# A change to a kernel

A Trainium2 kernel in raw Bass. Each change is traced through the code before it is run; then its result is given, and at the end why.

## The inputs

From the reference program:

~~~python
D_MODEL = 1024
BATCH = 1
SEQ = 128
DEPTH = 1
DEC_BATCH = 1
DEC_SEQ = 1024
PAST_LEN = 128
GRID_W = 64
GLA_HEADS = 4
GLA_KEY = D_MODEL // 2
GLA_VAL = D_MODEL
GLA_DK = GLA_KEY // GLA_HEADS
GLA_DV = GLA_VAL // GLA_HEADS
GATE_RANK = 16
GLA_TAU = 16.0
GLA_CHUNK = 64
S5_WIDTH = D_MODEL
S5_GROUP = 16
S5_GROUPS = S5_WIDTH // S5_GROUP
S5_STATE = 64
S5_CHUNK = 128
LRU_WIDTH = 3 * D_MODEL // 2
LRU_BLOCK = 128
LRU_BLOCKS = LRU_WIDTH // LRU_BLOCK
LRU_CONV = 4
LRU_C = 8.0
MLP_HIDDEN = 4 * D_MODEL
ALPHA = (2.0 * DEPTH) ** 0.25
BETA = (8.0 * DEPTH) ** -0.25
IN_WIDTHS = (GLA_KEY, GLA_KEY, GLA_VAL, GLA_VAL, 2 * GATE_RANK, S5_WIDTH, LRU_WIDTH, LRU_WIDTH, 3 * D_MODEL)
IN_COLS = sum(IN_WIDTHS)
kernel_name = "hybrid_gla_s5_rglru_flow_step"
F32 = jnp.float32
~~~

The reference program's inputs, by name, type and shape:

~~~text
x_prompt: float32 [1, 128, 1024]
x_sample: float32 [1, 1024, 1024]
state_gla: float32 [1, 1, 2, 4, 128, 256]
state_s5_re: float32 [1, 1, 2, 64, 64]
state_s5_im: float32 [1, 1, 2, 64, 64]
state_lru: float32 [1, 1, 2, 1536]
c: float32 [1, 1024]
c_ctx: float32 [1024]
w_ada: float32 [1, 1024, 6144]
b_ada: float32 [1, 6144]
w_in: float32 [1, 1024, 10272]
gla_w_gate: float32 [1, 2, 16, 512]
gla_b_gate: float32 [1, 2, 512]
gla_norm_g: float32 [1, 1024]
s5_lam_re: float32 [1, 2, 64, 64]
s5_lam_im: float32 [1, 2, 64, 64]
s5_log_step: float32 [1, 2, 64]
s5_b_re: float32 [1, 64, 64, 16]
s5_b_im: float32 [1, 64, 64, 16]
s5_c_re: float32 [1, 64, 16, 64]
s5_c_im: float32 [1, 64, 16, 64]
s5_d: float32 [1, 1024]
s5_w_glu: float32 [1, 1024, 1024]
lru_conv_w: float32 [1, 4, 1536]
lru_conv_b: float32 [1, 1536]
lru_w_a: float32 [1, 2, 12, 128, 128]
lru_b_a: float32 [1, 2, 1536]
lru_w_i: float32 [1, 2, 12, 128, 128]
lru_b_i: float32 [1, 2, 1536]
lru_lam: float32 [1, 2, 1536]
w_br_gla: float32 [1, 1024, 1024]
w_br_s5: float32 [1, 1024, 1024]
w_br_lru: float32 [1, 1536, 1024]
w_out: float32 [1, 1024, 1024]
ln1_g: float32 [1, 1024]
ln1_b: float32 [1, 1024]
ln2_g: float32 [1, 1024]
ln2_b: float32 [1, 1024]
w_mlp_in: float32 [1, 1024, 4096]
w_mlp_out: float32 [1, 4096, 1024]
~~~

## The kernel

This version passes the check below. Parts that the changes do not touch are left out, as marked.

~~~python
from contextlib import ExitStack
import numpy as np
import concourse.bass as bass
from concourse import mybir
F32 = mybir.dt.float32
F32R = mybir.dt.float32r
I32 = mybir.dt.int32
ALU = mybir.AluOpType
ACT = mybir.ActivationFunctionType
P = 128
D = 1024
KD = D // P
# ... lines 13 to 15 left out
NB = 3
BW = T // NB
# ... lines 18 to 21 left out
HEADS = 4
# ... lines 23 to 26 left out
GCH = 64
NPAIR = T // P
# ... lines 29 to 53 left out
    def __init__(self, eng, sem, i=0, per=0):
        self.eng, self.sem, self.base, self.per, self.n = eng, sem, i * per, per, 0
# ... lines 56 to 73 left out
class Core:
    def __init__(self, nc, ctx, dram):
        self.nc, self.ctx, self.dram = nc, ctx, dram
# ... lines 77 to 80 left out
    def sem(self, name):
        self.sems.append(self.nc.alloc_semaphore(name=f"stage{self.stage}_{name}"))
        return self.sems[-1]
# ... lines 84 to 87 left out
class Stream:
    def __init__(self, core, ctx, name, raw_width=UW):
# ... lines 90 to 94 left out
        self.lo = [ctx.enter_context(nc.sbuf_tensor(f"{name}_lo{s}", [P, UW], F32R)) for s in range(2)]
# ... lines 96 to 105 left out
    def load(self, sync, u, par, src, width=UW):
        sync.wait_ge(self.split_done, u + 1)
        sync.dma_start(self.raw[par][:, 0:width], src).then_inc(self.raw_in[par], 16)
# ... lines 109 to 146 left out
def modulate_and_lru(core, hhi, hlo, mod):
    nc, dram = core.nc, core.dram
    with ExitStack() as ctx:
# ... lines 150 to 152 left out
        def sem(name):
            return core.sem(name)
        NSR, NSC = 4, 5
# ... lines 156 to 188 left out
        at = [sb(f"at{d}", [P, T]) for d in range(2)]
# ... lines 190 to 208 left out
        NLATE = 6 * KD - NMOD1
        LATE_BANK = (3, 4, 7)
        with nc.Block() as block:
# ... lines 212 to 240 left out
                def store_y(i):
                    sync.wait_ge(y_done, i + 1)
                    sync.dma_start(dram["y_lru"][i + 1], y[:]).then_inc(y_out, 16)
# ... lines 244 to 313 left out
                def band(u, b, out, a=NLATE):
                    cols = slice(b * BW, (b + 1) * BW)
                    if a < NLATE:
                        part = late(a)
                    if b == 0:
                        pe.wait_ge(S.split_done, u + 3)
                    for k in range(KD):
                        w = slice(k * P, (k + 1) * P)
                        for n, (wts, r) in enumerate(((S.hi, hhi), (S.hi, hlo), (S.lo, hhi))):
                            mm = pe.matmul(out, wts[u % 2][:, w], r[:, k, cols],
                                           start=(k == 0 and n == 0), stop=(k == KD - 1 and n == 2))
                        if a < NLATE:
                            ins = pe.matmul(part[k][0], part[k][1], part[k][2], start=(k == 0), stop=(k == KD - 1))
                    if a < NLATE:
                        ins.then_inc(ada_used, 1)
                    return mm
# ... lines 330 to 487 left out
            def _(dve):
# ... lines 489 to 553 left out
                def modulation():
# ... lines 555 to 574 left out
                    for n in range(NB * KD + 1):
                        if n < NB * KD:
# ... lines 577 to 581 left out
                            for c, x0, x1 in parts:
                                ins = dve.tensor_scalar(h[n % 4][:, x0 - lo:x1 - lo], x[:, k, x0:x1], mod[:, KD + k, c:c + 1],
# ... lines 584 to 615 left out
def gla(core, hhi, hlo):
    nc, dram = core.nc, core.dram
    with ExitStack() as ctx:
# ... lines 619 to 621 left out
        def sem(name):
            return core.sem(name)
# ... lines 624 to 632 left out
        vt = sb("vt", [P, NPAIR, DV])
# ... lines 634 to 640 left out
        ident = sb("ident", [P, P])
        ones = sb("ones", [P, P])
        run = sb("run", [P, T], mybir.dt.bfloat16)
        kep = [sb(f"kep{s}", [P, BW]) for s in range(2)]
        osum = sb("osum", [P, BW])
        osq = [sb(f"osq{s}", [P, 2, BW]) for s in range(2)]
        scale = sb("gla_scale", [P, BW])
# ... lines 648 to 716 stand in the diff
            d, n = STEPS[s]
            if c == 0 and n == 0:
                return None
            if c == 0 and STEPS[s - 1][1] == 0:
                return cached[d]
            return state[(2 * s + c) % 6]
        def end_state(s, c):
            d, n = STEPS[s]
# ... lines 725 to 735 left out
        with nc.Block() as block:
            @block.sync
            def _(sync):
                sync.sem_inc(S.split_done, 2)
                def load(u):
                    S.load(sync, u, u % 2, dram["gla_units"][u])
                def load_cached(h):
                    if h:
                        sync.wait_ge(o_mm, NSTEP * (h - 1) + NPAIR + 2)
                    for d in range(2):
                        sync.dma_start(cached[d][:], dram["state_gla"][HEADS * d + h]).then_inc(state_in, 16)
# ... lines 747 to 755 stand in the diff
                load(1)
                sync.dma_start(keep[:], dram["keep"]).then_inc(small_in, 16)
                sync.dma_start(ident[:], dram["ident"]).then_inc(small_in, 16)
                load_cached(0)
# ... lines 760 to 782 stand in the diff
            def _(pool):
                pool.memset(ones[:], 1.0 / DV).then_inc(const_done, 1)
                pool.memset(eps[:], 1e-5).then_inc(const_done, 1)
                for d in range(2):
                    for s in range(2):
                        pool.memset(probs[d][s][:], 0.0).then_inc(const_done, 1)
                for u in range(len(UNITS)):
                    S.split_lo(pool, u, u % 2)
            @block.tensor
            def _(pe):
                def band(n):
                    u, b = divmod(n, NB)
                    if b == 0:
                        pe.wait_ge(S.split_done, u + 3)
                    if n >= 2:
                        pe.wait_ge(band_free, n - 1)
                    out = core.bank[n % 2][:, 0:BW]
                    cols = slice(b * BW, (b + 1) * BW)
                    for kk in range(KD):
                        w = slice(kk * P, (kk + 1) * P)
                        for x, (wts, r) in enumerate(((S.hi, hhi), (S.hi, hlo), (S.lo, hhi))):
                            mm = pe.matmul(out, wts[u % 2][:, w], r[:, kk, cols],
                                           start=(kk == 0 and x == 0), stop=(kk == KD - 1 and x == 2))
                    mm.then_inc(band_mm, 1)
                def item(key):
                    kind, h, d, x = key
                    n = ITEM[key]
                    if n >= 2:
                        on_dve, count = FREED[n - 2]
                        pe.wait_ge(free_dve if on_dve else free_act, count)
                    out = core.bank[6 + n % 2]
                    cols = slice(x * BW, (x + 1) * BW)
                    if kind == "gate":
                        mm = pe.matmul(out[:, 0:BW], wgate[32 * d:32 * d + RANK, h, :], glr[32 * d:32 * d + RANK, cols],
# ... lines 817 to 836 stand in the diff
                    d, n = STEPS[s]
                    cols = slice(n * P, (n + 1) * P)
                    if g >= 2:
                        pe.wait_ge(st_done, g - 1)
# ... lines 841 to 849 stand in the diff
                        if end_state(s, c) is None:
                            continue
                        half = c if d == 0 else 1 - c
                        rows = slice(GCH * half, GCH * half + GCH)
                        mm = pe.matmul(update_psum(s, c), kt[d][rows, n, :], vt[rows, n, :], start=True, stop=True)
                    mm.then_inc(sc_mm, 1)
                def outputs(h, s):
                    g = NSTEP * h + s
# ... lines 858 to 862 left out
                    for w in range(2):
                        out = out_psum(s)[:, w * P:(w + 1) * P]
                        vc = slice(w * P, (w + 1) * P)
                        mm = pe.matmul(out, vt[:, n, vc], probs[d][s % 2][:], start=True, stop=not inter)
                        for c in inter:
                            half = c if d == 0 else 1 - c
                            t0 = n * P + half * GCH
                            mm = pe.matmul(out[:, half * GCH:(half + 1) * GCH], start_state(s, c)[:, vc],
                                           qd[d][:, t0:t0 + GCH], start=False, stop=(c == inter[-1]))
                    mm.then_inc(o_mm, 1)
                pe.wait_ge(const_done, 6)
                for n in range(NB):
                    band(n)
                pe.wait_ge(band_free, NB)
                pe.wait_ge(small_in, 64)
                for key in PRE_GATES:
                    item(key)
                for n in range(NB, 4 * NB):
# ... lines 881 to 909 stand in the diff
                def unit_hi(u):
                    if u < len(UNITS):
# ... lines 912 to 914 left out
                def evac_band(n):
                    u, b = divmod(n, NB)
                    kind, h, w = UNITS[u]
                    cols = slice(b * BW, (b + 1) * BW)
                    src = core.bank[n % 2][:, 0:BW]
                    act.wait_ge(band_mm, n + 1)
                    if kind == "glr":
# ... lines 922 to 936 stand in the diff
                            act.wait_ge(rm_done, m - 1)
                        ins = act.activation(rr[m % 2][:], src, ACT.Silu)
                    ins.then_inc(band_free, 1)
                    if b == NB - 1:
                        unit_hi(u + 2)
                def evac_item(key):
                    kind, h, d, x = key
# ... lines 944 to 947 left out
                    if kind == "gate":
                        if h and x == 0:
                            act.wait_ge(o_mm, NSTEP * (h - 1) + NPAIR * (d + 1))
                        ins = act.activation(qd[d][:, x * BW:(x + 1) * BW], src[:, 0:BW], ACT.Identity,
                                             bias=params[:, h, d:d + 1])
                    elif kind == "key":
# ... lines 954 to 956 left out
                        ins = act.activation(kt[d][:, NB * y:NB * y + NB, :],
                                             src[:, 0:BW].rearrange("p (n m) -> p n m", n=NB), ACT.Copy)
                    elif kind == "var":
                        if NB * h + x:
                            act.wait_ge(gm_done, NB * h + x)
                        st(act.activation(scale[:], src[:, 0:BW], ACT.Ln, bias=eps[:, 0:1]))
                        act.sem_inc(free_act, 1)
# ... lines 964 to 973 stand in the diff
                    act.wait_ge(free_act, FREED[ITEM["gate", h, d, NB - 1]][1])
                    st(act.activation(ki[d][:], qd[d][:], ACT.Abs))
                    st(act.activation(ki[d][:], ki[d][:], ACT.Exp, scale=-1.0))
                    act.activation(ki[d][:], ki[d][:], ACT.Ln, bias=1.0).then_inc(ln_done, 1)
                def decays(h, d):
                    act.wait_ge(cum_done, 2 * h + d + 1)
                    st(act.activation(qd[d][:], ki[d][:], ACT.Exp, scale=1.0 / GLA_TAU))
                    act.activation(ki[d][:], ki[d][:], ACT.Exp, scale=-1.0 / GLA_TAU).then_inc(ec_done, 1)
                def square(h, b):
                    act.wait_ge(sub_done, NB * h + b + 1)
# ... lines 984 to 990 stand in the diff
                act.wait_ge(small_in, 64)
                for n in range(NB):
                    evac_band(n)
                for key in PRE_GATES:
                    evac_item(key)
                log_gates(0, 0)
                for n in range(NB, 3 * NB):
                    evac_band(n)
                decays(0, 0)
                for n in range(3 * NB, 4 * NB):
# ... lines 1001 to 1035 stand in the diff
                def forget(h, d):
                    dve.wait_ge(ln_done, 2 * h + d + 1)
                    st(dve.scalar_tensor_tensor(qd[d][:], qd[d][:], 0.0, ki[d][:], ALU.min, ALU.subtract))
                def accumulate(h, d):
                    a, c = qd[d][:], ki[d][:]
                    if d:
                        a, c = rev(a), rev(c)
                    dve.tensor_tensor_scan(c, run[:], a, 0.0, ALU.mult, ALU.add).then_inc(cum_done, 1)
                def keys(h, d):
                    dve.wait_ge(band_free, NB * UNITS.index(("k", h, 0)) + NB)
                    dve.wait_ge(ec_done, 2 * h + d + 1)
# ... lines 1047 to 1052 stand in the diff
                        g, y = divmod(m - 2, NB)
# ... lines 1054 to 1060 stand in the diff
                def queries(h, d):
                    dve.tensor_tensor(qd[d][:], q[:], qd[d][:], ALU.mult).then_inc(gated, 1)
# ... lines 1063 to 1070 stand in the diff
                        dve.tensor_copy(ov, psum).then_inc(o_done, 1)
                    else:
                        dve.tensor_tensor(ov, ov, psum, ALU.add).then_inc(o_done, 1)
                def advance(h, s):
                    g = NSTEP * h + s
                    d, n = STEPS[s]
# ... lines 1077 to 1082 left out
                    for c in range(2):
# ... lines 1084 to 1090 left out
                        if src is None:
# ... lines 1092 to 1094 left out
                                                        update_psum(s, c), ALU.mult, ALU.add))
                    st.sync()
                    dve.sem_inc(st_done, 1)
# ... lines 1098 to 1107 stand in the diff
                    ov = band_of(h, b)
                    dve.tensor_tensor(osum[:], ov[:, 0], ov[:, 1], ALU.add).then_inc(os_done, 1)
                def centre(h, b):
                    key = ("mean", h, 0, b)
                    dve.wait_ge(item_mm, ITEM[key] + 1)
                    mean = item_bank(key)[:, 0:BW].unsqueeze(1).to_broadcast([P, 2, BW])
                    ins = dve.tensor_tensor(band_of(h, b), band_of(h, b), mean, ALU.subtract)
                    ins.then_inc(free_dve, 1)
                    dve.wait_ge(free_dve, FREED[ITEM[key]][1])
# ... lines 1117 to 1140 stand in the diff
                dve.wait_ge(const_done, 6)
                forget(0, 0)
                accumulate(0, 0)
                keys(0, 0)
                ended(0, 0, 0)
                ended(0, 0, 1)
                queries(0, 0)
                ended(0, 0, 2)
                for h in range(HEADS):
                    for s in range(NSTEP):
                        advance(h, s)
                        if s:
# ... lines 1153 to 1209 stand in the diff
KW = SCH * S5I
def s5_and_gates(core, hhi, hlo):
    nc, dram = core.nc, core.dram
    with ExitStack() as ctx:
# ... lines 1214 to 1216 left out
        def sem(name):
            return core.sem(name)
        H1, H2 = slice(0, S5P), slice(S5P, P)
        UNITS_U, UNITS_G = KD, 3 * KD
        UNITS = UNITS_U + UNITS_G
        BANDS_U = NB * UNITS_U
        LEAD = 12
        LAST = NBT
# ... lines 1225 to 1235 left out
        ident = sb("s5_ident", [P, P])
        gate = [sb(f"gate{s}", [P, T]) for s in range(2)]
        up = [g[:].rearrange("p (s c) -> p s c", s=SCH) for g in gate]
        with ExitStack() as early:
# ... lines 1240 to 1248 left out
            sq = tmp_sb("phsq", [P, 2, GROUPS])
# ... lines 1250 to 1285 left out
        tab_in, y_out = [tab_in0, tab_in1], [y_out0, y_out1]
# ... lines 1287 to 1461 left out
                def band(n):
                    u, b = divmod(n, NB)
                    par = u % 2
                    if b == 0:
                        pe.wait_ge(S.split_done, u + 3)
                    if n >= 2:
                        pe.wait_ge(band_free, n - 1)
                    out = core.bank[n % 2][:, 0:BW]
                    cols = slice(b * BW, (b + 1) * BW)
                    for k in range(KD):
                        w = slice(k * P, (k + 1) * P)
                        for x, (wts, r) in enumerate(((S.hi, hhi), (S.hi, hlo), (S.lo, hhi))):
                            mm = pe.matmul(out, wts[par][:, w], r[:, k, cols],
                                           start=(k == 0 and x == 0), stop=(k == KD - 1 and x == 2))
                    mm.then_inc(band_done, 1)
                def item(k):
                    if k >= 2:
                        pe.wait_ge(item_free, k - 1)
                    return core.bank[2 + k % 2]
# ... lines 1481 to 1885 left out
def merge(core, mod, x1, xsum):
    nc, dram = core.nc, core.dram
    with ExitStack() as ctx:
# ... lines 1889 to 1891 left out
        def sem(name):
            return core.sem(name)
        USED0 = 9
        GLU, LRU, GLA_, S5_, OUT = range(5)
        ORDER = [list(range(8)), [8, 9, 10, 11, 0, 1, 2, 3, 4, 5, 6, 7], [8, 9, 10, 11, 0, 1, 2, 3],
# ... lines 1897 to 1911 left out
        y_out = [sem(f"y_out{s}") for s in range(2)]
# ... lines 1913 to 1929 left out
        def fill_act(act, n, src=None, slot=None, f=None):
# ... lines 1931 to 1944 left out
        def fill_dve(dve, n, src=None, slot=None, f=None):
# ... lines 1946 to 2150 left out
def layer_norm(core, x, xsum, gain, bias, name, store=None):
    nc, dram = core.nc, core.dram
# ... lines 2153 to 2156 left out
        def sem(n):
            return core.sem(f"{name}_{n}")
        ones = sb("ones", [P, P])
        eps = sb("eps", [P, 1])
        g, be = sb("g", [P, KD]), sb("b", [P, KD])
        sq = [sb(f"sq{b}", [P, KD, BW]) for b in range(NB)]
        qs = [sb(f"qs{b}", [P, BW]) for b in range(NB)]
        sd = [sb(f"sd{b}", [P, BW]) for b in range(NB)]
        const_done, g_in, mean_mm, cent_done, sq_done, qs_done, var_mm, sd_done, norm_done, dve_s, out_done, y_out = (
            sem(n) for n in ("const_done", "g_in", "mean_mm", "cent_done", "sq_done", "qs_done", "var_mm", "sd_done", "norm_done", "dve_s",
                             "out_done", "y_out"))
# ... lines 2168 to 2224 left out
    nc, dram = core.nc, core.dram
# ... lines 2226 to 2229 left out
        def sem(name):
            return core.sem(name)
# ... lines 2232 to 2239 left out
        sq = sb("mlp_sq", [P, BW])
# ... lines 2241 to 2367 left out
def build(nc, dram):
    with ExitStack() as ctx:
        core = Core(nc, ctx, dram)
        mod = ctx.enter_context(nc.sbuf_tensor("mod", [P, 6 * KD, 2], F32))
# ... lines 2372 to 2377 left out
        x1 = ctx.enter_context(nc.sbuf_tensor("x1", [P, KD, T], F32))
# ... lines 2379 to 2398 left out
def layout(a):
    f = {n: np.asarray(v) for n, v in a.items()}
    cols = np.cumsum((0, 512, 512, 1024, 1024, 32, 1024, 1536, 1536, 3072))
# ... lines 2402 to 2421 left out
    pad = np.zeros((D, P), np.float32)
    pad[:, 0:RANK], pad[:, 32:32 + RANK] = glr[:, 0:RANK], glr[:, RANK:]
    uq, uk, uv, ur = (units(m, slice(None)) for m in (q, k, v, r))
# ... lines 2425 to 2434 stand in the diff
    out["gla_wgate"] = wgate
    prm = np.concatenate([f["gla_b_gate"][0].reshape(2, HEADS, P),
                          f["gla_norm_g"][0].reshape(HEADS, 2, P).transpose(1, 0, 2)], axis=0)
    out["gla_params"] = np.ascontiguousarray(prm.transpose(2, 1, 0))
    out["s5_units"] = np.concatenate([units(u, slice(None)), ug])
    out["s5_lam"] = np.ascontiguousarray(np.stack([f["s5_lam_re"][0], f["s5_lam_im"][0]]).transpose(0, 1, 3, 2)).reshape(2, P, GROUPS)
# ... lines 2441 to 2449 left out
    order = [LBLK - HG + k for k in range(HG)] + list(range(LBLK - HG))
# ... lines 2451 to 2469 left out
def kernel(**inputs):
# ... lines 2471 to 2473 left out
    arrays, dram = {}, {}
    for name, a in layout(inputs).items():
        arrays[f"in_{name}"] = a
        dram[name] = nc.dram_tensor(f"in_{name}", a.shape, mybir.dt.from_np(a.dtype), kind="ExternalInput").ap()
    for name, shape in SCRATCH.items():
        dram[name] = nc.dram_tensor(f"mid_{name}", shape, F32, kind="Internal").ap()
    for name, shape in OUTPUTS.items():
        dram[name] = nc.dram_tensor(f"out_{name}", shape, F32, kind="ExternalOutput").ap()
    build(nc, dram)
    got = run_bass_kernel_spmd(nc, [arrays], core_ids=[0]).results[0]
# ... lines 2484 to 2488 left out
~~~

## The check

Each version is built for the chip and then run in the instruction-level simulator with its race detector on. The run must end, and the outputs must be finite and agree with the reference within bounds. A version can fail by a data race, a semaphore race, a deadlock, NaN or inf, wrong values, a read of memory that it has not written, or a refusal by the build. The simulator fills memory that was never written with NaN and refuses most reads of bytes that still belong to an earlier tile. The race detector takes semaphore waits and drains, with what follows from them, as order. Queue order serves between TensorE's matmuls and transposes, except in the row-tile case below; on another engine it does not order a compute instruction's write after an earlier compute instruction's read, whatever the distance. It also counts as data races, when nothing orders them, two engines on one PSUM bank and 32-partition quadrant, reads included; two matmuls from different row tiles of one tiling mode into one bank and quadrant; and two Pool instructions in which different Q7 cores both read or both write the same 16 partitions, the cores being counted from each operand's start partition. A wait on an engine's compute instruction covers its earlier compute instructions. Most reads of SBUF or PSUM bytes last written under another tensor's name are refused, padding included.

## Change 1, to the kernel above

~~~diff
--- before.py
+++ after.py
@@ -648,69 +648,90 @@
         eps = sb("gla_eps", [P, 1])
         rr = [sb(f"rr{s}", [P, BW]) for s in range(2)]
         (small_in, state_in, band_mm, band_free, item_mm, free_act, free_dve, act_s, dve_s, ln_done, cum_done, ec_done, ke_done,
-         gated, sc_mm, st_done, o_mm, o_done, os_done, sub_done, sq_done, vs_done, rs_done, gm_done, rm_done, y_done, y_out, final_done,
+         k_free, gated, sc_mm, st_done, o_mm, o_done, os_done, sub_done, sq_done, vs_done, rs_done, gm_done, rm_done, final_done,
          const_done) = (
             sem(n) for n in (
                 "small_in", "state_in", "band_mm", "band_free", "item_mm", "free_act", "free_dve", "act_s", "dve_s", "ln_done",
-                "cum_done", "ec_done", "ke_done", "gated", "sc_mm", "st_done", "o_mm", "o_done", "os_done", "sub_done",
-                "sq_done", "vs_done", "rs_done", "gm_done", "rm_done", "y_done", "y_out", "final_done", "const_done"))
+                "cum_done", "ec_done", "ke_done", "k_free", "gated", "sc_mm", "st_done", "o_mm", "o_done", "os_done", "sub_done",
+                "sq_done", "vs_done", "rs_done", "gm_done", "rm_done", "final_done", "const_done"))
+        y_out = [sem(f"y_out{b}") for b in range(NB)]
         final_out = [sem(f"final_out{d}") for d in range(2)]
         NSTEP = 2 * NPAIR
         STEPS = [(0, n) for n in range(NPAIR)] + [(1, 0)] + [(1, n) for n in range(NPAIR - 1, 0, -1)]
         PIECES = ((0, 1, 2), (0, 2, 1))
-        NVT = (NPAIR + 1) // 2
+        LAST = HEADS - 1
+        VALUES = [[(0, 1), (2, 3), (4, 5), (6, 7), (8,)]] + [[(0,)] + [(n,) for n in range(NPAIR - 1, 0, -1)]] * LAST
+        FREED_AT = {n: s for s, (d, n) in enumerate(STEPS) if d}
+        SILU = [(w, b) for w in range(2) for b in range(NB)]
+        SILU_LAST = [(w, b) for b in (2, 1, 0) for w in range(2)]
         UNITS = [("glr", 0, 0), ("q", 0, 0), ("k", 0, 0), ("v", 0, 0), ("v", 0, 1)]
-        HEAD_BANDS = []
+        HEAD_UNIT = []
         for h in range(HEADS):
-            first = NB * len(UNITS)
-            if h + 1 < HEADS:
-                UNITS += [("v", h + 1, 0), ("v", h + 1, 1), ("q", h + 1, 0), ("k", h + 1, 0)]
+            HEAD_UNIT.append(len(UNITS))
+            if h < LAST:
+                UNITS += [("v", h + 1, 0), ("v", h + 1, 1), ("k", h + 1, 0), ("q", h + 1, 0)]
+            else:
+                UNITS += [("r", LAST, 0), ("r", LAST, 1)]
             if h:
                 UNITS += [("r", h - 1, 0), ("r", h - 1, 1)]
-            HEAD_BANDS.append(range(first, NB * len(UNITS)))
-        TAIL_BANDS = range(NB * len(UNITS), NB * len(UNITS) + 2 * NB)
-        UNITS += [("r", HEADS - 1, 0), ("r", HEADS - 1, 1)]
+        def norm_band(h, i):
+            return i if h < LAST else NB - 1 - i
         def step_band(h, s):
-            at = s if h else (s if s < 12 else None)
-            if h + 1 == HEADS:
-                at = s - 12 if s >= 12 else None
-            return [] if at is None else [HEAD_BANDS[h][at]]
+            first = NB * HEAD_UNIT[h]
+            if h == LAST:
+                return [first + s] if s < 6 else [first + s - 2] if 8 <= s < 14 else []
+            return [first + s] if h or s < 12 else []
         def step_items(h, s):
             got = []
             if s == 0:
-                got.append(("gate", h, 1, 2))
-            if h and 1 <= s <= NB:
-                got.append(("mean", h - 1, 0, s - 1))
-            if h and 4 <= s < 4 + NB:
-                got.append(("var", h - 1, 0, s - 4))
+                if h:
+                    got.append(("value", h, 0, NPAIR - 1))
+                got.append(("gate", h, 1, 0))
+            if s == 1:
+                got += [("gate", h, 1, 1), ("gate", h, 1, 2)]
+            if h and 6 <= s < 6 + NB:
+                got.append(("mean", h - 1, 0, s - 6))
             if 7 <= s < 7 + NB:
                 got.append(("key", h, 1, s - 7))
-            if h + 1 < HEADS:
+            if h < LAST:
+                if s == 0 and h:
+                    got.append(("key", h, 0, 2))
                 if s == 9:
                     got += [("gate", h + 1, 0, 0), ("gate", h + 1, 0, 1)]
                 if s == 10:
                     got.append(("gate", h + 1, 0, 2))
-                if s >= 15:
-                    got.append(("key", h + 1, 0, s - 15))
+                if s >= 10:
+                    got.append(("value", h + 1, 0, s - 10))
+                if s >= 16:
+                    got.append(("key", h + 1, 0, s - 16))
+            else:
+                if s == 0:
+                    got.append(("key", h, 0, 2))
+                if s in (13, 16):
+                    got.append(("mean", h, 0, (s - 13) // 3))
+                if s == 15:
+                    got.append(("var", h, 0, 0))
+            if h and 8 <= s < 8 + NB:
+                got.append(("var", h - 1, 0, s - 8))
             return got
-        def turn_items(h):
-            return [("value", h, 0, x) for x in range(NVT)] + [("gate", h, 1, 0), ("gate", h, 1, 1)]
         PRE_GATES = [("gate", 0, 0, b) for b in range(NB)]
         PRE_KEYS = [("key", 0, 0, x) for x in range(NB)]
-        TAIL_MEANS = [("mean", HEADS - 1, 0, b) for b in range(NB)]
-        TAIL_VARS = [("var", HEADS - 1, 0, b) for b in range(NB)]
+        PRE_VALUES = [("value", 0, 0, x) for x in range(len(VALUES[0]))]
+        TAIL = [("var", LAST, 0, 1), ("mean", LAST, 0, 2), ("var", LAST, 0, 2)]
         ITEM, FREED = {}, []
-        order = PRE_GATES + PRE_KEYS
+        order = PRE_GATES + PRE_KEYS + PRE_VALUES
         for h in range(HEADS):
-            order = order + turn_items(h)
             for s in range(NSTEP):
                 order = order + step_items(h, s)
         counts = [0, 0]
-        for key in order + TAIL_MEANS + TAIL_VARS:
+        for key in order + TAIL:
             on_dve = key[0] == "mean"
             ITEM[key] = len(FREED)
             counts[on_dve] += 1
             FREED.append((on_dve, counts[on_dve]))
+        def last_value(h, s):
+            n = STEPS[s][1]
+            return next(("value", h, 0, x) for x, group in enumerate(VALUES[h]) if n in group)
         def item_bank(key):
             return core.bank[6 + ITEM[key] % 2]
         def start_state(s, c):
@@ -747,9 +768,11 @@
                 def store_final(h, d):
                     sync.wait_ge(final_done, 2 * h + d + 1)
                     sync.dma_start(dram["new_gla"][HEADS * d + h], final[d][:]).then_inc(final_out[d], 16)
-                def store_y(h):
-                    sync.wait_ge(y_done, h + 1)
-                    sync.dma_start(dram["y_gla"][2 * h + 2:2 * h + 4].rearrange("a p n -> p a n"), o[h % 2][:]).then_inc(y_out, 16)
+                def store_y(h, j):
+                    w, b = (SILU if h < LAST else SILU_LAST)[j]
+                    cols = slice(b * BW, (b + 1) * BW)
+                    sync.wait_ge(rm_done, 2 * NB * h + j + 1)
+                    sync.dma_start(dram["y_gla"][2 * h + 2 + w][:, cols], o[h % 2][:, w, cols]).then_inc(y_out[b], 16)
                 load(0)
                 sync.dma_start(wgate[0:64], dram["gla_wgate"]).then_inc(small_in, 16)
                 sync.dma_start(params[:], dram["gla_params"]).then_inc(small_in, 16)
@@ -760,23 +783,31 @@
                 for u in range(2, 7):
                     load(u)
                 for h in range(HEADS):
-                    first = HEAD_BANDS[h][0] // NB
+                    first = HEAD_UNIT[h]
+                    store_final(h, 0)
                     load(first + 2)
+                    if h >= 2:
+                        store_y(h - 2, 2 * NB - 1)
                     load(first + 3)
-                    store_final(h, 0)
-                    if h >= 2:
-                        store_y(h - 2)
-                    if h + 1 < HEADS:
+                    if h < LAST:
                         load(first + 4)
                         load(first + 5)
-                    store_final(h, 1)
-                    if h + 1 < HEADS:
+                        store_final(h, 1)
                         load_cached(h + 1)
-                    for u in range(first + 6, HEAD_BANDS[h][-1] // NB + 3):
-                        load(u)
-                store_y(HEADS - 2)
-                store_y(HEADS - 1)
-                sync.wait_ge(y_out, 16 * HEADS)
+                        if h:
+                            load(first + 6)
+                            load(first + 7)
+                            for j in range(2 * NB - 1):
+                                store_y(h - 1, j)
+                    else:
+                        for j in range(2 * NB):
+                            if j == 2:
+                                store_final(h, 1)
+                            store_y(h - 1, j)
+                for j in range(2 * NB):
+                    store_y(LAST, j)
+                for b in range(NB):
+                    sync.wait_ge(y_out[b], 32 * HEADS)
                 for d in range(2):
                     sync.wait_ge(final_out[d], 16 * HEADS)
             @block.gpsimd
@@ -817,20 +848,22 @@
                                        start=True, stop=True)
                     elif kind == "key":
                         pe.wait_ge(ke_done, NB * (2 * h + d) + x + 1)
+                        kp = kep[(NB * (2 * h + d) + x) % 2]
                         for y in range(NB):
-                            mm = pe.transpose(out[:, y * P:(y + 1) * P], kep[x % 2][:, y * P:(y + 1) * P], ident[:])
+                            mm = pe.transpose(out[:, y * P:(y + 1) * P], kp[:, y * P:(y + 1) * P], ident[:])
                     elif kind == "value":
-                        for y in range(min(2, NPAIR - 2 * x)):
-                            n0 = (2 * x + y) * P
+                        group = VALUES[h][x]
+                        pe.wait_ge(band_free, NB * UNITS.index(("v", h, 1)) + group[-1] // NB + 1)
+                        for y, n0 in enumerate(group):
                             for w in range(2):
                                 c0 = y * DV + w * P
-                                mm = pe.transpose(out[:, c0:c0 + P], v[:, w, n0:n0 + P], ident[:])
+                                mm = pe.transpose(out[:, c0:c0 + P], v[:, w, n0 * P:(n0 + 1) * P], ident[:])
                     elif kind == "mean":
                         pe.wait_ge(os_done, NB * h + x + 1)
                         mm = pe.matmul(out[:, 0:BW], ones[:], osum[:], start=True, stop=True)
                     else:
                         pe.wait_ge(vs_done, NB * h + x + 1)
-                        mm = pe.matmul(out[:, 0:BW], ones[:], osq[x % 2][:, 0, :], start=True, stop=True)
+                        mm = pe.matmul(out[:, 0:BW], ones[:], osq[(NB * h + x) % 2][:, 0, :], start=True, stop=True)
                     mm.then_inc(item_mm, 1)
                 def scores(h, s):
                     g = NSTEP * h + s
@@ -841,9 +874,11 @@
                         pe.wait_ge(o_done, g - 1)
                     if n == 0:
                         pe.wait_ge(gated, 2 * h + d + 1)
-                    if s == 0:
-                        pe.wait_ge(free_act, FREED[ITEM["value", h, 0, NVT - 1]][1])
-                    if s >= NPAIR and (n == 0 or n % 3 == 2):
+                    if d == 0:
+                        pe.wait_ge(free_act, FREED[ITEM[last_value(h, s)]][1])
+                        if n % 3 == 0:
+                            pe.wait_ge(free_act, FREED[ITEM["key", h, 0, PIECES[0].index(n // 3)]][1])
+                    elif n == 0 or n % 3 == 2:
                         pe.wait_ge(free_act, FREED[ITEM["key", h, 1, PIECES[1].index(n // 3)]][1])
                     pe.matmul(scores_psum(s), ki[d][:, cols], qd[d][:, cols], start=True, stop=True)
                     for c in range(2):
@@ -881,29 +916,22 @@
                     band(n)
                 for key in PRE_KEYS:
                     item(key)
-                for n in range(4 * NB, 5 * NB):
-                    band(n)
+                band(4 * NB)
+                band(4 * NB + 1)
+                item(PRE_VALUES[0])
+                band(4 * NB + 2)
+                for key in PRE_VALUES[1:]:
+                    item(key)
                 for h in range(HEADS):
-                    pe.wait_ge(band_free, 5 * NB if h == 0 else HEAD_BANDS[h - 1][2 * NB])
-                    for key in turn_items(h):
-                        item(key)
-                    scores(h, 0)
                     for s in range(NSTEP):
-                        if s + 1 < NSTEP:
-                            scores(h, s + 1)
+                        scores(h, s)
                         for n in step_band(h, s):
                             band(n)
                         for key in step_items(h, s):
                             item(key)
                         outputs(h, s)
-                for x in range(NB):
-                    band(TAIL_BANDS[x])
-                    item(TAIL_MEANS[x])
-                band(TAIL_BANDS[NB])
-                for x in range(NB):
-                    item(TAIL_VARS[x])
-                for x in (4, 5):
-                    band(TAIL_BANDS[x])
+                for key in TAIL:
+                    item(key)
             @block.scalar
             def _(act):
                 st = Chain(act, act_s)
@@ -922,15 +950,18 @@
                         ins = act.activation(glr[:, cols], src, ACT.Copy)
                     elif kind in "qk":
                         if h:
-                            act.wait_ge(gated, 2 * h)
+                            act.wait_ge(gated if kind == "q" else k_free, 2 * h)
                         if kind == "q":
                             ins = act.activation(q[:, cols], src, ACT.Copy, scale=DK ** -0.5)
                         else:
                             ins = act.activation(k[:, cols], src, ACT.Copy)
                     elif kind == "v":
                         if h:
-                            act.wait_ge(item_mm, ITEM["value", h - 1, 0, NVT - 1] + 1)
+                            act.wait_ge(item_mm, ITEM["value", h - 1, 0, len(VALUES[h - 1]) - 1] + 1)
                         ins = act.activation(v[:, w, cols], src, ACT.Copy)
+                    elif h == LAST:
+                        act.wait_ge(item_mm, ITEM["value", h, 0, NPAIR - 1] + 1)
+                        ins = act.activation(v[:, w, cols], src, ACT.Silu)
                     else:
                         m = 2 * NB * h + NB * w + b
                         if m >= 2:
@@ -964,10 +995,11 @@
                         act.activation(scale[:], scale[:], ACT.Exp, scale=-0.5).then_inc(rs_done, 1)
                         return
                     else:
-                        if h and x == 0:
-                            act.wait_ge(o_mm, NSTEP * h)
-                        n = min(2, NPAIR - 2 * x)
-                        ins = act.activation(vt[:, 2 * x:2 * x + n, :],
+                        group = VALUES[h][x]
+                        n0, n = group[0], len(group)
+                        if h:
+                            act.wait_ge(o_mm, NSTEP * (h - 1) + FREED_AT[n0] + 1)
+                        ins = act.activation(vt[:, n0:n0 + n, :],
                                              src[:, 0:n * DV].rearrange("p (n m) -> p n m", n=n), ACT.Copy)
                     ins.then_inc(free_act, 1)
                 def log_gates(h, d):
@@ -984,7 +1016,8 @@
                     if NB * h + b >= 2:
                         hb, bb = divmod(NB * h + b - 2, NB)
                         act.wait_ge(item_mm, ITEM["var", hb, 0, bb] + 1)
-                    act.activation(osq[b % 2][:], o[h % 2][:, :, b * BW:(b + 1) * BW], ACT.Square).then_inc(sq_done, 1)
+                    y = norm_band(h, b)
+                    act.activation(osq[(NB * h + b) % 2][:], o[h % 2][:, :, y * BW:(y + 1) * BW], ACT.Square).then_inc(sq_done, 1)
                 unit_hi(0)
                 unit_hi(1)
                 act.wait_ge(const_done, 6)
@@ -1001,35 +1034,34 @@
                     evac_band(n)
                 for key in PRE_KEYS:
                     evac_item(key)
-                for n in range(4 * NB, 5 * NB):
-                    evac_band(n)
+                evac_band(4 * NB)
+                evac_band(4 * NB + 1)
+                evac_item(PRE_VALUES[0])
+                evac_band(4 * NB + 2)
+                for key in PRE_VALUES[1:]:
+                    evac_item(key)
                 for h in range(HEADS):
-                    for key in turn_items(h):
-                        evac_item(key)
                     for s in range(NSTEP):
                         for n in step_band(h, s):
                             evac_band(n)
                         for key in step_items(h, s):
                             evac_item(key)
-                        if s == 0:
+                        if s == 1:
                             log_gates(h, 1)
-                        if h and 2 <= s < 2 + NB:
-                            square(h - 1, s - 2)
                         if s == 4:
                             decays(h, 1)
-                        if h + 1 < HEADS:
+                        if h and 7 <= s < 7 + NB:
+                            square(h - 1, s - 7)
+                        if h < LAST:
                             if s == 10:
                                 log_gates(h + 1, 0)
                             if s == 13:
                                 decays(h + 1, 0)
-                for x in range(2):
-                    evac_band(TAIL_BANDS[x])
-                    square(HEADS - 1, x)
-                square(HEADS - 1, 2)
-                for x in range(NB):
-                    evac_item(TAIL_VARS[x])
-                for x in range(2, 2 * NB):
-                    evac_band(TAIL_BANDS[x])
+                        elif s in (14, 17):
+                            square(h, (s - 14) // 3)
+                evac_item(TAIL[0])
+                square(LAST, 2)
+                evac_item(TAIL[2])
             @block.vector
             def _(dve):
                 st = Chain(dve, dve_s)
@@ -1047,6 +1079,7 @@
                     last = slice(GCH - 1, T, GCH) if d == 0 else slice(0, T, GCH)
                     st.mark(dve.tensor_copy(dec[d][:], qd[d][:, last]))
                     st(dve.tensor_tensor(ki[d][:], k[:], ki[d][:], ALU.mult))
+                    dve.sem_inc(k_free, 1)
                 def ended(h, d, x):
                     m = NB * (2 * h + d) + x
                     if m >= 2:
@@ -1054,7 +1087,7 @@
                         dve.wait_ge(item_mm, ITEM["key", g // 2, g % 2, y] + 1)
                     y = PIECES[d][x]
                     n = BW // GCH
-                    dve.tensor_tensor(kep[x % 2][:].rearrange("p (c t) -> p c t", t=GCH),
+                    dve.tensor_tensor(kep[m % 2][:].rearrange("p (c t) -> p c t", t=GCH),
                                       ki[d][:, y * BW:(y + 1) * BW].rearrange("p (c t) -> p c t", t=GCH),
                                       dec[d][:, y * n:(y + 1) * n].unsqueeze(2).to_broadcast([P, n, GCH]),
                                       ALU.mult).then_inc(ke_done, 1)
@@ -1063,8 +1096,8 @@
                 def collect(h, s):
                     d, n = STEPS[s]
                     dve.wait_ge(o_mm, NSTEP * h + s + 1)
-                    if s == 0 and h >= 2:
-                        dve.wait_ge(y_out, 16 * (h - 1))
+                    if d == 0 and n % NB == 0 and h >= 2:
+                        dve.wait_ge(y_out[n // NB], 32 * (h - 1))
                     ov = o[h % 2][:, :, n * P:(n + 1) * P]
                     psum = out_psum(s).rearrange("p (v t) -> p v t", v=2)
                     if d == 0:
@@ -1098,10 +1131,13 @@
                     if n == 0:
                         dve.sem_inc(final_done, 1)
                 def band_of(h, b):
-                    return o[h % 2][:, :, b * BW:(b + 1) * BW]
+                    y = norm_band(h, b)
+                    return o[h % 2][:, :, y * BW:(y + 1) * BW]
                 def total(h, b):
-                    if b == 0:
+                    if h < LAST:
                         dve.wait_ge(o_done, NSTEP * (h + 1))
+                    else:
+                        dve.wait_ge(o_done, NSTEP * h + FREED_AT[max(NB * norm_band(h, b), 1)] + 1)
                     if h or b:
                         hb, bb = divmod(NB * h + b - 1, NB)
                         dve.wait_ge(item_mm, ITEM["mean", hb, 0, bb] + 1)
@@ -1117,24 +1153,22 @@
                     dve.sem_inc(sub_done, 1)
                 def spread(h, b):
                     dve.wait_ge(sq_done, NB * h + b + 1)
-                    sq = osq[b % 2]
+                    sq = osq[(NB * h + b) % 2]
                     dve.tensor_tensor(sq[:, 0], sq[:, 0], sq[:, 1], ALU.add).then_inc(vs_done, 1)
                 def normalise(h, b):
                     dve.wait_ge(rs_done, NB * h + b + 1)
                     for w in range(2):
-                        ov = o[h % 2][:, w, b * BW:(b + 1) * BW]
+                        ov = band_of(h, b)[:, w]
                         st.mark(dve.scalar_tensor_tensor(ov, ov, params[:, h, 2 + w:3 + w], scale[:], ALU.mult, ALU.mult))
                     st.sync()
                     dve.sem_inc(gm_done, 1)
-                def resonate(h, x):
-                    w, b = divmod(x, NB)
-                    m = 2 * NB * h + x
+                def resonate(h, j):
+                    w, b = (SILU if h < LAST else SILU_LAST)[j]
+                    cols = slice(b * BW, (b + 1) * BW)
+                    gain = v[:, w, cols] if h == LAST else rr[(2 * NB * h + j) % 2][:]
                     dve.wait_ge(band_free, NB * UNITS.index(("r", h, w)) + b + 1)
-                    ov = o[h % 2][:, w, b * BW:(b + 1) * BW]
-                    dve.tensor_tensor(ov, ov, rr[m % 2][:], ALU.mult).then_inc(rm_done, 1)
-                    if x == 2 * NB - 1:
-                        dve.wait_ge(rm_done, m + 1)
-                        dve.sem_inc(y_done, 1)
+                    ov = o[h % 2][:, w, cols]
+                    dve.tensor_tensor(ov, ov, gain, ALU.mult).then_inc(rm_done, 1)
                 st(dve.memset(run[:], 1.0))
                 st(dve.memset(run[:, ::GCH], 0.0))
                 dve.wait_ge(small_in, 64)
@@ -1153,57 +1187,68 @@
                             collect(h, s - 1)
                         elif h:
                             collect(h - 1, NSTEP - 1)
+                        if h and 8 <= s < 8 + NB:
+                            spread(h - 1, s - 8)
+                        if h and 7 <= s < 7 + NB:
+                            centre(h - 1, s - 7)
+                        if h and 6 <= s < 6 + NB:
+                            total(h - 1, s - 6)
+                        if s == 3:
+                            forget(h, 1)
+                        if s == 4:
+                            accumulate(h, 1)
+                        if s == 6:
+                            keys(h, 1)
+                            ended(h, 1, 0)
+                        if s == 7:
+                            ended(h, 1, 1)
+                            queries(h, 1)
+                        if s == 8:
+                            ended(h, 1, 2)
+                        if h and 9 <= s < 9 + NB:
+                            normalise(h - 1, s - 9)
                         if h >= 2 and s == 0:
                             resonate(h - 2, 2 * NB - 1)
-                        if h and s <= NB:
-                            if s:
-                                centre(h - 1, s - 1)
-                            if s < NB:
-                                total(h - 1, s)
-                        if s == 5:
-                            keys(h, 1)
-                            queries(h, 1)
-                        if h and NB <= s < 2 * NB:
-                            spread(h - 1, s - NB)
-                        if h and 4 <= s < 4 + NB:
-                            normalise(h - 1, s - 4)
-                        if s == 2:
-                            forget(h, 1)
-                        if s == 3:
-                            accumulate(h, 1)
-                        if s == 6:
-                            ended(h, 1, 0)
-                            ended(h, 1, 1)
-                        if s == 7:
-                            ended(h, 1, 2)
-                        if h + 1 < HEADS:
-                            if s == 11:
+                        if h and h < LAST and s >= 13:
+                            resonate(h - 1, s - 13)
+                        if h == LAST and 9 <= s < 9 + 2 * NB:
+                            resonate(h - 1, s - 9)
+                        if h < LAST:
+                            if s == 12:
                                 forget(h + 1, 0)
-                            if s == 12:
+                            if s == 13:
                                 accumulate(h + 1, 0)
-                            if s == 14:
+                            if s == 15:
                                 keys(h + 1, 0)
                                 ended(h + 1, 0, 0)
+                            if s == 16:
                                 ended(h + 1, 0, 1)
+                                queries(h + 1, 0)
+                            if s == 17:
+                                ended(h + 1, 0, 2)
+                        else:
+                            if s in (13, 16):
+                                total(h, (s - 13) // 3)
+                            if s in (14, 17):
+                                centre(h, (s - 14) // 3)
                             if s == 15:
-                                queries(h + 1, 0)
+                                spread(h, 0)
                             if s == 16:
-                                ended(h + 1, 0, 2)
-                        if h and s > 12:
-                            resonate(h - 1, s - 13)
-                collect(HEADS - 1, NSTEP - 1)
-                resonate(HEADS - 2, 2 * NB - 1)
-                m = HEADS - 1
-                for b in range(NB):
-                    total(m, b)
-                    centre(m, b)
-                    if b:
-                        spread(m, b - 1)
-                spread(m, NB - 1)
-                for b in range(NB):
-                    normalise(m, b)
-                for x in range(2 * NB):
-                    resonate(m, x)
+                                normalise(h, 0)
+                            if s == 17:
+                                resonate(h, 0)
+                                resonate(h, 1)
+                collect(LAST, NSTEP - 1)
+                total(LAST, 2)
+                spread(LAST, 1)
+                centre(LAST, 2)
+                normalise(LAST, 1)
+                spread(LAST, 2)
+                resonate(LAST, 2)
+                resonate(LAST, 3)
+                normalise(LAST, 2)
+                resonate(LAST, 4)
+                resonate(LAST, 5)
 G4 = 4
 NBT = GROUPS // G4
 LAGS = SCH + 1
@@ -2425,10 +2470,12 @@
     seq = [units(pad, slice(None))[0], uq[0], uk[0], uv[0], uv[1]]
     for h in range(HEADS):
         if h + 1 < HEADS:
-            seq += [uv[2 * h + 2], uv[2 * h + 3], uq[h + 1], uk[h + 1]]
+            seq += [uv[2 * h + 2], uv[2 * h + 3], uk[h + 1], uq[h + 1]]
+        else:
+            seq += [ur[2 * h], ur[2 * h + 1]]
         if h:
             seq += [ur[2 * h - 2], ur[2 * h - 1]]
-    out["gla_units"] = np.stack(seq + [ur[2 * HEADS - 2], ur[2 * HEADS - 1]])
+    out["gla_units"] = np.stack(seq)
     wgate = np.zeros((64, HEADS, DK), np.float32)
     for e in range(2):
         wgate[32 * e:32 * e + RANK] = f["gla_w_gate"][0, e].reshape(RANK, HEADS, DK)
~~~

### Trace

1. Hunks in order.
 - Semaphores: `k_free` is added, `y_done` is removed, and `y_out` becomes three.
 - Tables: `VALUES`, `FREED_AT`, `SILU`, `HEAD_UNIT`, `step_items` and the `ITEM`/`FREED` order are rebuilt. They drive banks 6 and 7.
 - Sync: y is stored per (w, band) on `rm_done`, and the order of loads changes.
 - PE: `kep` and `osq` are indexed by running count, values wait on `band_free`, scores wait per value and per key piece, scores lose their lookahead, and `turn_items` is gone.
 - ScalarE: k waits on `k_free`, v waits on the last value item, last-head r goes into `v`, and `vt` evacuation waits on `FREED_AT`.
 - DVE: keys increments `k_free`, collect waits on `y_out[band]`, and the normalisation chain moves to steps 6 to 11.
 - Layout: the order of units changes to match `UNITS`.

2. Sizes. BW = 384 from the band slices and T = 1152, so NPAIR = 9, NSTEP = 18, NB = 3. `STEPS` puts d = 0 at s = 0..8, then (1,0) at s = 9, n = 8 at s = 10, and n = 1 at s = 17.

3. Unit order against layout. `UNITS` for h < 3 is v, v, k, q and then r(h-1). Layout stacks `uv, uv, uk[h+1], uq[h+1]` and then `ur[2*h-2], ur[2*h-1]`. For the last head both put r(3) before r(2). These agree.

4. Does `queries(h+1, 0)` read q early, now that q follows k? `keys` waits only for the k bands. The q bands are evacuated at s = 9..11 and `decays(h+1, 0)` runs on ScalarE at s = 13. `keys` waits `ec_done, 2*h+d+1`, and that wait covers ScalarE's earlier instructions, so q is complete at DVE s = 15.

5. Is k overwritten while it is read? k(h+1) is evacuated at s = 6..8 behind `k_free, 2*(h+1)`. The second increment of head h comes after `st(...)` in `keys(h, 1)` at DVE step 6. That read has completed, so the overwrite is ordered.

6. `vt` reuse. For h = 1, x = 0 the group is (0,) and `FREED_AT[0]` = 9, so the wait is `o_mm` ≥ 10. The item stands at s = 10, after outputs(0, 9). For x = 8, n = 1, the wait is 18 and the item is at s = 0 of the next head. Both can be met.

7. v reuse at s = 0 of head 1. ScalarE's band evacuation waits for item ("value", 1, 0, 8). PE issues it straight after that band, and the band itself needs only older bands freed. No cycle here.

8. `y_out[b]`. At h = 2 collect waits for 32, the two stores of head 0 in band b. Head 1's stores need `rm_done` from resonate(1, ·) at h = 2, s ≥ 13, or later, after the three waits in collect(2, 0), collect(2, 3) and collect(2, 6). Only head 0's increments can meet them.

9. Pre-loop values. The group (0, 1) waits `band_free` ≥ 13, and band 12 precedes the item. The groups up to (8,) need at most 15, and band 14 has been issued by then. Head 0 has no mean or var items. Its steps run key(0,1,·) at s = 7..9 behind ended(0,1,·) at DVE steps 6, 7 and 8, so head 0 proceeds.

10. Head 1, the middle of the loop. Item lists from `step_items(1, s)`:
 - s = 1: gate(1,1,1), gate(1,1,2)
 - s = 6: mean(0,0)
 - s = 7: mean(0,1), key(1,1,0)
 - s = 8: mean(0,2), key(1,1,1), var(0,0)
 Var is appended last, since `if h and 8 <= s < 8 + NB` stands at the end of the function.

11. Does each item find its bank free? `item` waits on `FREED[n - 2]`.
 - mean(0,1) needs gate(1,1,2), evacuated by ScalarE at s = 1.
 - key(1,1,0) needs mean(0,0), freed by centre(0,0) at DVE step 7.
 - mean(0,2) needs mean(0,1), freed by centre(0,1) at DVE step 8. Before that, DVE runs spread(0,0), which waits for square(0,0) at ScalarE step 7, and that follows centre(0,0). All of this can be met.
 - key(1,1,1) needs key(1,1,0), evacuated by ScalarE at step 7.
 - var(0,0) has mean(0,2) two places before it, so it waits `free_dve` ≥ 3.

12. Who makes `free_dve` reach 3? The increment is `ins.then_inc(free_dve, 1)` in `centre`, once per mean. The DVE loop has `if h and 7 <= s < 7 + NB: centre(h - 1, s - 7)`, so centre(0,2) runs at DVE step 9. Only two increments exist by the end of DVE step 8.

13. Can DVE reach centre(0,2)? Step 9 opens with `advance(1, 9)`, then `collect(h, s - 1)` = collect(1, 8). Its printed wait is `dve.wait_ge(o_mm, NSTEP * h + s + 1)` = 27, which outputs(1, 8) supplies.

14. Where is outputs(1, 8) on PE? The step body is scores, bands, `for key in step_items(h, s): item(key)`, then `outputs(h, s)`. PE is held at item var(0,0) in step 8, ahead of outputs(1, 8). The cycle is therefore: PE var(0,0) waits for centre(0,2); centre(0,2) stands behind collect(1, 8) on DVE; collect(1, 8) waits for outputs(1, 8); outputs(1, 8) stands behind var(0,0) on PE. The PE waits precede the work on one in-order stream, so no schedule avoids it.

15. Did the removed code have the same spacing? It had mean(h-1, x) at PE s = x+1 and centre(h-1, x) at the same DVE step, with var from s = 4. centre(·,2) at step 3 came before any var item. Centre now trails its mean by a step, while var(0) shares step 8 with mean(2).

16. Could an unprinted line release it? `free_dve` counts are checked in `centre` itself by `dve.wait_ge(free_dve, FREED[ITEM[key]][1])`, which matches one increment per mean. An extra increment elsewhere would contradict that accounting. The skipped wait of `advance(1, 9)` is not needed for the cycle.

17. Remaining places. Last-head r into `v` waits for item ("value", 3, 0, 8), which reads v last. `kep[m % 2]` and its reader use the same count. `osq` matches by NB*h+b in square, spread and var. No fault was found in these, and they lie at or beyond the stall.

18. Weighing. The accesses traced up to head 1, step 8 are ordered. There PE and DVE wait on each other through bank 6/7 reuse, and this is certain on every schedule. The forecast is a deadlock.

Verdict before the run: it deadlocks (chance of passing: 3 in 100).

### Result

The version deadlocked.

~~~text
DeadlockException: Deadlock detected!
simulate(): machine quiescent with 17 timeline(s) still parked — deadlock:
  core 0 I-4869: parked on SemWait { wait: SyncWait { sync_type: semaphore, id: 133, ant_name: Some("stage2_final_done"), wait_mode: sem_ge_imm, wait_value: Some(4), wait_reg: None }, receive_overhead_ns: 0 }
  core 0 I-4994: parked on SemWait { wait: SyncWait { sync_type: semaphore, id: 102, ant_name: Some("stage2_gla_hi_done"), wait_mode: sem_ge_imm, wait_value: Some(15), wait_reg: None }, receive_overhead_ns: 35 }
  core 0 I-6418: parked on SemWait { wait: SyncWait { sync_type: semaphore, id: 113, ant_name: Some("stage2_free_dve"), wait_mode: sem_ge_imm, wait_value: Some(3), wait_reg: None }, receive_overhead_ns: 12 }
  core 0 I-8471: parked on SemWait { wait: SyncWait { sync_type: semaphore, id: 111, ant_name: Some("stage2_item_mm"), wait_mode: sem_ge_imm, wait_value: Some(41), wait_reg: None }, receive_overhead_ns: 8 }
[cut]
~~~

## Trying a fix

Steps 12 to 14 found it. The `stage2_free_dve` wait for 3 is `var(0,0)` in head 1; `item_mm` 41 is its evacuation, since `ITEM` is 40. `mean(0,2)` two places earlier sets the 3. Listing var first makes `mean(0,1)` the bank's predecessor, freed at DVE step 8.

~~~diff
--- before.py
+++ after.py
@@ -684,4 +684,6 @@
         def step_items(h, s):
             got = []
+            if h and 8 <= s < 8 + NB:
+                got.append(("var", h - 1, 0, s - 8))
             if s == 0:
                 if h:
@@ -712,6 +714,4 @@
                 if s == 15:
                     got.append(("var", h, 0, 0))
-            if h and 8 <= s < 8 + NB:
-                got.append(("var", h - 1, 0, s - 8))
             return got
         PRE_GATES = [("gate", 0, 0, b) for b in range(NB)]
~~~

Step 8 becomes var(0,0), mean(0,2), key(1,1,1). The var now needs `free_dve` 2 and spread(0,0), both supplied by DVE step 8, which needs only outputs(1, 7). At step 9, var(0,1) needs centre(0,2), also reachable. Step 10 and the last head have free predecessors as well. All three engines share the rebuilt order, so counts still match. The remaining risk is a race or wrong value beyond the old stall, in lines left out. Chance of passing: 82 in 100.

The patched version passed the check.

The pass confirms that the new order is free of deadlock and race under this check; the patched version was not run on a chip. The patch cures the fault and keeps the change's schedule. It gives up a little freedom: var(0,1) now stands ahead of key(1,1,2) at step 9.

"needs only outputs(1, 7)" is false: `spread` also waits on `sq_done`, and `centre` on `item_mm`.

## Why change 1 failed

The rule comes from the code: `item` waits on `FREED[n - 2]`, so the release two places back must not stand behind work that PE issues after the item. Before the change, each var in the step loop came in a later step than the third mean's release. A chip would hang too (not run): the Trainium skill's page on debugging hangs lists unsatisfiable semaphore waits as a cause.

The trace in hindsight. Step 14 decided it, joining the two-items-back wait of steps 11 and 12 to the place of outputs(1, 8) on PE. The trace never computed the item's index, which is 40; the message's `item_mm` wait for 41 is ScalarE's wait for that item. Steps 13 and 16 touch the left-out lines of `advance` but do not need them, since collect(1, 8) alone closes the cycle. The 1152 in step 2 rests on a left-out line, though the last group `(8,)` of head 0 in `VALUES` bears out the 9 blocks of 128. Step 7 is wrong that the band needs only older bands freed: `band` also waits on `S.split_done` when `b == 0`. The result settles step 16's doubt: no unprinted increment releases the wait. Step 17 found no further fault, and the patched version's pass agrees. It is wrong that all its places lie at or beyond the stall: `kep` is in use from head 0, and `square(0, 0)` writes `osq` in step 7 of head 1.

To carry over. When work items that share two alternating PSUM banks are reordered or delayed, number the items and check that the release of the item two places back does not stand, on its engine, behind a wait for something the matmul queue issues later. Check this within one step as well as across steps.
